# A change to a kernel

A Trainium2 kernel in raw Bass. Each change is traced through the code before it is run; then its result is given, and at the end why.

## The inputs

From the reference program:

~~~python
D_MODEL = 1024
BATCH = 1
SEQ = 256
DEPTH = 2
CHUNK = 64
N_MIXERS = 2
GLA_HEADS = 4
GLA_DK = D_MODEL // 2
GLA_DV = D_MODEL
GLA_DK_HEAD = GLA_DK // GLA_HEADS
GLA_DV_HEAD = GLA_DV // GLA_HEADS
GLA_GATE_RANK = 16
GLA_GATE_TAU = 16.0
GLA_IN_WIDTH = 2 * GLA_DK + 2 * GLA_DV + GLA_GATE_RANK
ATT_HEADS = 16
ATT_HEAD_DIM = D_MODEL // ATT_HEADS
LEFT_CHUNKS = 8
BAND = (LEFT_CHUNKS + 1) * CHUNK
MAX_REL = 128
N_REL = 2 * MAX_REL + 1
D_FF = 4 * D_MODEL
DEEPNORM_ALPHA = (2.0 * DEPTH) ** 0.25
DEEPNORM_BETA = (8.0 * DEPTH) ** -0.25
LN_EPS = 1e-5
RMS_EPS = 1e-6
NEG_INF = -1e30
N_GLA_LAYERS = (DEPTH + 1) // 2
N_ATT_LAYERS = DEPTH // 2
DEPTH_2 = 1
POOL_WIDTH = D_MODEL // 2
POOL_GROUPS = 4
POOL_GROUP_DIM = POOL_WIDTH // POOL_GROUPS
POOL_WINDOWS = (2, 4, 8, 16)
N_HEADS = 8
HEAD_DIM = 64
ATTN_WIDTH = N_HEADS * HEAD_DIM
ROT_DIM = HEAD_DIM // 4
ROPE_THETA = 500000.0
IDX_HEADS = 8
IDX_DIM = 64
TOPK_MAX = 256
Q_BLOCK = 128
N_BRANCH = 2
D_FF_2 = 2816
def setup_inputs(seed=0):
    out = dict(first_inputs(seed))
    for name, value in second_inputs(seed + 1).items():
        if name != "x":
            out[name + "_2"] = value
    return out
def setup_inputs(seed=0):
    import zlib
    import numpy as np
    out = dict(_drawn_inputs(seed))
    spreads = {}
    factors = {'gla_b_gk': 4.377,
     'gla_g_norm': 6.865,
     'att_b_in': 4.776,
     'att_rel_bias': 4.151,
     'conv_b_2': 4.264}
    for name, (base, spread) in spreads.items():
        noise = np.random.default_rng([zlib.crc32(name.encode()), seed]).standard_normal(out[name].shape)
        drawn = base * np.exp(spread * noise) if base else spread * noise
        out[name] = __import__('jax').numpy.asarray(drawn.astype(out[name].dtype))
    for name, factor in factors.items():
        out[name] = (out[name] * factor).astype(out[name].dtype)
    return out
~~~

## The kernel

This version passes the check below. Parts that the changes do not touch are left out, as marked.

~~~python
from contextlib import ExitStack
import numpy as np
import concourse.bass as bass
from concourse import mybir
F32 = mybir.dt.float32
F32R = mybir.dt.float32r
I32 = mybir.dt.int32
ACT = mybir.ActivationFunctionType
ALU = mybir.AluOpType
AX = mybir.AxisListType
P = 128
D = 1024
KT = D // P
S = 256
ST = S // P
DEPTH = 2
CHUNK = 64
NCH = S // CHUNK
GLA_H, GLA_DK, GLA_DV, GLA_RANK = 4, 128, 256, 16
ATT_H, HD = 16, 64
MAX_REL = 128
D_FF = 4096
ALPHA = (2.0 * DEPTH) ** 0.25
LN_EPS, RMS_EPS = 1e-5, 1e-6
# ... lines 25 to 27 left out
ATT2_H = 8
# ... lines 29 to 34 left out
CW = 2048
N_RAW, N_SPLIT, N_ADA_RING = 4, 2, 3
ADA_COLS = 6 * D
ADA_CHUNKS = KT * ADA_COLS // CW
# ... lines 39 to 52 left out
VEC = {}
_at = 0
for _name, _n in VEC_PARTS:
    VEC[_name] = _at
    _at += _n
N_VEC = _at
class Tok:
    def __init__(self, sem, base, loop=None, step=None):
        self.sem, self.base, self.loop, self.step = sem, base, loop, step
    def value(self, loop, i):
        if self.loop is None:
            return self.base
        step = self.step if self.step is not None else self.loop.per.get(self.sem, 0)
        if self.loop is loop:
            return self.base + step * i
        return self.base + step * (self.loop.n - 1)
# ... lines 69 to 82 left out
class Queues:
# ... lines 84 to 86 left out
        self.done = {k: sem(f"{k}_done") for k in self.items}
        self.count = {}
        self.loop = None
# ... lines 90 to 94 left out
        self.count[s] = self.count.get(s, 0) + by
        return Tok(s, self.count[s], self.loop)
    def add(self, engine, make, waits, inc=None, by=1):
        flat = []
        def spread(ws):
            for w in ws:
                if isinstance(w, (list, tuple)):
                    spread(w)
                elif w is not None:
                    flat.append(w)
        spread(waits)
        s = self.done[engine] if inc is True else inc
        tok = self.token(s, by) if s is not None else None
        self.items[engine].append((make, flat, s, by, self.loop))
        return tok
    def pe(self, make, *waits, inc=None):
        return self.add("pe", make, waits, inc)
    def act(self, make, *waits, inc=True):
        return self.add("act", make, waits, inc)
    def dve(self, make, *waits, inc=True):
        return self.add("dve", make, waits, inc)
    def pool(self, make, *waits, inc=True):
        return self.add("pool", make, waits, inc)
    def repeat(self, n, body):
        loop = Loop(n)
        marks = {k: len(v) for k, v in self.items.items()}
        self.loop = loop
        body(loop)
        self.loop = None
        for s, per in loop.per.items():
            self.count[s] += per * (n - 1)
        for k, v in self.items.items():
            inside = v[marks[k]:]
            if inside:
                v[marks[k]:] = [(loop, inside)]
    def emit(self, name, e):
        seen = {}
        def wait(w, loop):
# ... lines 133 to 137 left out
            if seen.get(id(w.sem), 0) < v:
# ... lines 139 to 158 left out
def build(nc, weights, ada, vecs, x_in, w_gk2, rel_bias, pool_w, rope, pool_count, out):
    with ExitStack() as ctx:
        def sb(name, shape, dt=F32):
            return ctx.enter_context(nc.sbuf_tensor(name, shape, dt))
        def sem(name):
            return ctx.enter_context(nc.semaphore(name))
# ... lines 165 to 167 left out
        ada_raw = [sb(f"ada_raw{i}", [P, CW]) for i in range(N_ADA_RING)]
        raw_full = [sem(f"raw_full{i}") for i in range(N_RAW)]
        hi_full = [sem(f"hi_full{i}") for i in range(N_SPLIT)]
        lo_full = [sem(f"lo_full{i}") for i in range(N_SPLIT)]
        chunk_done = sem("chunk_done")
        ada_full = [sem(f"ada_full{i}") for i in range(N_ADA_RING)]
        ada_used = sem("ada_used")
        bank_free = [sem(f"bank_free{i}") for i in range(2)]
        vec_in, x_arrived, w2_in = sem("vec_in"), sem("x_arrived"), sem("w2_in")
# ... lines 177 to 180 left out
        res = sb("res", [P, KT, S])
        dev = sb("dev", [P, KT, S])
        act_hi = sb("act_hi", [P, KT, S], F32R)
        act_lo = sb("act_lo", [P, KT, S], F32R)
        vec = sb("vec", [P, N_VEC])
        mods = [sb(f"mods{i}", [P, 48]) for i in range(DEPTH)]
        norm_scale = sb("norm_scale", [P, 2, KT])
        gate1 = sb("gate1", [P, KT])
# ... lines 189 to 196 stand in the diff
        arena_at = nc.sbuf_base
# ... lines 198 to 207 left out
        ps = ctx.enter_context(nc.psum_tensor("ps", [P, 8, 512], F32))
# ... lines 209 to 215 stand in the diff
            return vec[:, VEC[name] + n:VEC[name] + n + 1]
# ... lines 217 to 254 left out
        def products(hi, lo, wide, nk, outs, m_hi, m_lo, k0=0, ready=None, fresh=True, token_major=False):
# ... lines 256 to 275 left out
        def project(evac, act_k=KT, ready=None, wide=256, token_major=False, cols=None, m=None, nk=KT):
# ... lines 277 to 289 left out
            done = chunk_products(j, products(hi, lo, wide, nk, outs, hi_m, lo_m, ready=ready,
                                              token_major=token_major), waits=[free])
            evac(work[b].rearrange("p (n t) -> p n t", n=2), done, bank_free[b])
            return done
        def accumulate(outs, m, nk=KT, wide=256, waits=(), ready=None):
            j, hi, lo = next_chunk()
            return chunk_products(j, products(hi, lo, wide, nk, outs, *m, ready=ready), waits=waits)
        def y_tiles(first, n):
            return [(y_acc[:, first + i, :], 2 + (first + i) // 2) for i in range(n)]
        ada_state = {"n": 0}
        def ada_chunk(extra=()):
# ... lines 301 to 311 left out
            else:
                t = q.add("dve", lambda e: e.scalar_tensor_tensor(out=a, in0=ada_raw[r][:, :], scalar=c_act[:, k:k + 1],
# ... lines 314 to 319 stand in the diff
            m_ps = ps[:, 7, 0:16]
            t = None
            for n in range(16):
                t = pe(lambda e, n=n: e.matmul(ps[:, 7, n:n + P], ada_acc[:, (first + n) * P:(first + n + 1) * P],
                                               ones_sq[:, :], start=True, stop=True, skip_group_check=True),
                       *((ada_state["tok"], ada_state.get("mods"), consts, waits) if n == 0 else ()),
                       inc=True if n == 15 else None)
            b = VEC["b_ada"] + 48 * layer + first
            ada_state["mods"] = dve(lambda e: e.tensor_tensor(mods[layer][:, first:first + 16], m_ps,
                                                              vec[:, b:b + 16], ALU.add), t)
            ada_state["summed"] = t
            return ada_state["mods"]
        def mod(layer, which, n=None):
# ... lines 333 to 355 stand in the diff
        consts = consts[-1]
# ... lines 357 to 360 left out
        g_sg = ar("sg", [P, KT, S])
# ... lines 362 to 387 left out
        t = pool(lambda e: e.affine_select(out=bwd_v, in_=bwd_v, compare_op=ALU.is_gt, fill=0.0, base=0,
# ... lines 389 to 395 stand in the diff
                run = 1
# ... lines 397 to 399 left out
                if run >= 2:
                    j0 = j
                    def body(loop):
                        for u in range(4):
                            jj = j0 + u
                            size = SIZES[jj]
                            freed = Tok(lo_full[jj % 2], (jj - 4) // 2 + 1, q.loop, 2)
                            q.add("sp", lambda e, jj=jj, size=size: e.dma_start(
                                weight_raw[jj % 4][:, 0:size],
                                weights[bass.ds(loop.i * 4 + jj, 1), :, 0:size].squeeze(0)),
                                [freed], raw_full[jj % 4], 16)
                    q.repeat(run, body)
# ... lines 412 to 418 stand in the diff
                    j += 1
        queue_weight_loads()
# ... lines 421 to 433 stand in the diff
                    t = pe(lambda e, k=k: e.matmul(mean_ps, ones_d[:, :], dev[:, k, :], start=(k == 0),
# ... lines 435 to 437 left out
                cent = []
# ... lines 439 to 442 left out
            else:
                cent = [z_toks[2 * h:2 * h + 2] for h in range(4)]
            sq_t = []
# ... lines 446 to 471 stand in the diff
                        op0=ALU.mult, op1=ALU.add), y_done, x_toks[k], *free_dev))
            return out_t
        state = {}
        def layer_norm_stage(idx, y_done, gate_t, sc, sh, next_vec_t):
# ... lines 476 to 479 left out
            if sc is not None:
# ... lines 481 to 484 left out
                t2 = dve(lambda e: e.tensor_tensor(norm_scale[:, 1, :], norm_scale[:, 1, :], sh, ALU.add), t1)
# ... lines 486 to 529 stand in the diff
                                                       ALU.mult), t)
        for _ in range(KT):
            ada_chunk()
        for j in range(N_SPLIT):
# ... lines 534 to 545 stand in the diff
        project(evac_gk, wide=P, ready=ready)
# ... lines 547 to 554 left out
        gate_read = zt[-1]
# ... lines 556 to 573 left out
        def evac_to(dst, eng, scale=1.0, key=None):
            def evac(b, done, s):
                box.setdefault(key, []).append(
                    q.add("act", lambda e: e.activation(dst, b, ACT.Copy, scale=scale), [done], s) if eng == "act"
                    else q.add("dve", lambda e: e.tensor_scalar(dst, b, scale, None, ALU.mult), [done], s))
# ... lines 579 to 597 left out
        a_ps = ps[:, 2, :].rearrange("p (a t) -> p a t", a=4)
# ... lines 599 to 605 stand in the diff
            prev = gh.get(h - 1)
            for t in range(ST):
                c = slice(t * P, (t + 1) * P)
                pe(lambda e, t=t, c=c: e.matmul(a_ps[:, t, :], g_kn[:, h, c], g_q[:, h, c], start=True, stop=True,
                                                skip_group_check=True), kn_t, qf_t, gate_read, prev and prev["a"])
# ... lines 611 to 634 left out
        def gla_out(h):
# ... lines 636 to 644 left out
            for v in range(2):
                for c in range(1, NCH):
                    o_mm = pe(lambda e, v=v, c=c: e.matmul(
                        o_ps[:, v, c * CHUNK:(c + 1) * CHUNK], g_st[:, c - 1, v * P:(v + 1) * P],
# ... lines 649 to 671 stand in the diff
        for h in range(GLA_H):
            gla_scores(h)
            project(evac_g(h))
# ... lines 675 to 688 stand in the diff
            for n in range(KT // tiles):
                done = accumulate(y_tiles(n * tiles, tiles), m or (act_hi, act_lo), nk=nk, wide=wide,
                                  waits=waits if n == 0 else (), ready=ready if n == 0 else None)
                if ada_n:
# ... lines 693 to 701 stand in the diff
        def up_down(tag, ready, y_read, n_blocks, n_tiles, evac_up, buffers, in_loop=None, after_first=None, after_loop=None):
# ... lines 703 to 707 left out
                def evac(b, done, s):
                    buf[("split", p)] = evac_up(block, p, b, done, s, buf[("y", p)], buf[("split", p)])
# ... lines 710 to 751 left out
        def mlp(tag, ready, y_read, in_loop=None, after_first=None, after_loop=None):
# ... lines 753 to 771 left out
        def ada_step(k, k_col, g, extra):
            n = ada_state["n"]
            a = ada_acc[:, g * CW:(g + 1) * CW]
            landed = Tok(ada_full[n % N_ADA_RING], (n // N_ADA_RING + 1) * 16, q.loop, 16 if q.loop else None)
# ... lines 776 to 785 stand in the diff
        state["arena_free"] = everything()
        gt = gate_plus_one(0, 2)
        ready = layer_norm_stage(0, y_done, gt, mod(0, 4), mod(0, 3), ada_state["mods"])
# ... lines 789 to 802 left out
        y_done = mlp("mlp0", ready, state["z"], ada_loop, ada_first, ada_last)
# ... lines 804 to 808 left out
        ready = layer_norm_stage(1, y_done, gt, mod(1, 1), mod(1, 0), ada_state["mods"])
# ... lines 810 to 843 left out
            def turn(h):
                s, pp = s_sb[h % 2], pt_ps[h % 2]
                old = h_of.get(h - 2, {})
                for a in range(3):
                    t = pe(lambda e, a=a: e.matmul(pp[:, a, :], s[:, a * P:(a + 1) * P], ident[:, :], is_transpose=True,
                                                   start=True, stop=True, skip_group_check=True),
                           h_of[h]["scaled"], old.get("pt"), free, inc=True if a == 2 else None)
                h_of[h]["turned"] = t
                h_of[h]["pt"] = act(lambda e: e.activation(pt_sb[h % n_pt], pp, ACT.Copy), t,
                                    h_of.get(h - n_pt, {}).get("pv"), free)
# ... lines 854 to 877 left out
        arena_free = state["arena_free"]
        masked = []
        box = {}
# ... lines 881 to 887 left out
            def evac(b, done, s):
                t = act(lambda e: e.activation(dst[:, first % KT, :], b[:, 0, :], ACT.Identity,
                                               bias=v_of("att_b", first)), done, arena_free)
                t2 = q.add("act", lambda e: e.activation(dst[:, first % KT + 1, :], b[:, 1, :], ACT.Identity,
                                                         bias=v_of("att_b", first + 1)), [done, arena_free], s)
                box.setdefault("qk", []).extend([t, t2])
# ... lines 894 to 906 left out
        scores, turn, values = attention("att", at_q, at_k, at_v, ATT_H, bias1, out_tile1, at_s,
                                         [x[:, :, :] for x in at_pt], at_st, [arena_free, state["ps_free"]])
# ... lines 909 to 934 left out
        y_done = out_projection(att_ready, waits=[fr])
# ... lines 936 to 939 left out
        ready = layer_norm_stage(2, y_done, gt, mod(1, 4), mod(1, 3), ada_state["mods"])
        y_done = mlp("mlp1", ready, state["z"])
# ... lines 942 to 945 left out
        ready, _ = rms_stage("norm_mix", z)
        ar = Arena("mix")
        arena_free = state["arena_free"]
# ... lines 949 to 954 left out
        m_up = ar("up", [P, 4, S])
        m_ik = ar("ik", [P, S])
        m_iw = ar("iw", [P, ST, IDX_H])
        m_q, m_k = ar("q", [P, 4, S]), ar("k", [P, 4, S])
        m_v = ar("v", [P, ST, 512])
# ... lines 960 to 975 left out
        box = {}
        j, hi, lo = next_chunk()
# ... lines 978 to 998 left out
        done = chunk_products(j, groups, waits=[Tok(bank_free[b], w // 2)])
# ... lines 1000 to 1003 left out
        def rope_tiles(x, n, tok):
            rp = ps[:, 7, 0:n * S].rearrange("p (a t) -> p a t", a=n)
            mm = pe(lambda e: e.matmul(rp, rot_t, x, start=True, stop=True, skip_group_check=True), tok, t_tab,
                    rope_state["free"], inc=True)
            a, b = rope_tmp[0][:, 0:n, :], rope_tmp[1][:, 0:n, :]
            cb, sbb = (v.unsqueeze(1).broadcast_to([P, n, S]) for v in (cos_t, sin_t))
            t1 = dve(lambda e: e.tensor_tensor(a, x, cb, ALU.mult), tok, t_tab, rope_state["free"])
            t2 = dve(lambda e: e.tensor_tensor(b, rp, sbb, ALU.mult), mm)
            t3 = dve(lambda e: e.tensor_tensor(x, a, b, ALU.add), t1, t2)
            rope_state["free"] = [t3]
            return t3
        def evac_plain(dst, first, key, n=2):
            def evac(b, done, s):
                box.setdefault(key, []).append(q.add("act", lambda e: e.activation(
                    dst[:, first:first + n, :], b[:, 0:n, :], ACT.Copy), [done, arena_free], s))
            return evac
        background = []
        def drip(n):
            for _ in range(min(n, len(background))):
                background.pop(0)()
# ... lines 1024 to 1058 left out
        for a, cols, n in ((0, slice(0, P), P), (1, slice(P, 3 * P), S)):
# ... lines 1060 to 1076 left out
        q_t = [rope_tiles(m_q[:, 0:2, :], 2, box["q"][0])]
        drip(6)
# ... lines 1079 to 1109 stand in the diff
                           h)]
        scores, turn, values = attention(
# ... lines 1112 to 1114 left out
        def pool_group(g, first_tok):
# ... lines 1116 to 1126 left out
            t2 = dve(lambda e: e.tensor_tensor(u[:, 0:16], o[:, 0:16], u[:, 0:16], ALU.subtract), t1)
# ... lines 1128 to 1135 stand in the diff
        mix_ready, pool_mm = [], []
        for half in range(2):
# ... lines 1138 to 1147 left out
            for i in range(2):
                g = 2 * half + i
                h = rounded[i]
                t1 = dve(lambda e, g=g, i=i, mp=mp: e.tensor_scalar(rstd[:, :], mp[:, i, :], v_of("pool_scale", g), None,
                                                                    ALU.mult), rounded, prev_t)
# ... lines 1153 to 1171 stand in the diff
                done = accumulate(y_tiles(4 * n, 4), m, nk=4, wide=512, waits=waits if n == 0 else (),
# ... lines 1173 to 1179 left out
        in_done = Tok(chunk_done, stream["j"] - 4)
# ... lines 1181 to 1189 left out
        y_done = out_projection(merged_ready, waits=[prod2])
# ... lines 1191 to 1194 left out
        ready, _ = rms_stage("norm_ffn", [[z[k], keep[k]] for k in range(KT)])
        ar = Arena("conv")
        cv = [ar(f"cv{i}", [P, 2, S]) for i in range(2)]
        sig = [ar(f"sig{i}", [P, S]) for i in range(2)]
        hid_hi = [ar(f"hi{i}", [P, 1, S], F32R) for i in range(2)]
        hid_lo = [ar(f"lo{i}", [P, 1, S], F32R) for i in range(2)]
        arena_free = state["arena_free"]
        def evac_conv(block, p, b, done, s, y_tok, split_tok):
# ... lines 1203 to 1213 left out
            a = dve(lambda e: e.scalar_tensor_tensor(
                out=cv[p][:, 0, 2:S], in0=b[:, 0, 0:S - 2], scalar=col("conv_w", 0, 0), in1=cv[p][:, 0, 2:S],
                op0=ALU.mult, op1=ALU.add), t1[0])
# ... lines 1217 to 1225 stand in the diff
            return dve(lambda e: e.tensor_tensor(hid_lo[p][:, 0, :], cv[p][:, 0, :], hid_hi[p][:, 0, :].bitcast(F32),
                                                 ALU.subtract), h, t, y_tok)
        y_done = up_down("conv", ready, z, FT2, 1, evac_conv, (hid_hi, hid_lo))
        z = residual([y_done], None, [[k] for k in keep], 1.0, state["dev_free"])
        _, xs = rms_stage("norm_final", z, next_u=False)
# ... lines 1231 to 1251 left out
def _tiles(w, c0, n, k0=0, nk=KT):
    return w[k0 * P:(k0 + nk) * P, c0:c0 + n].reshape(nk, P, n).transpose(1, 0, 2).reshape(P, nk * n)
def _weights(a):
    parts = []
# ... lines 1256 to 1263 left out
        up = [_tiles(w1, 256 * i, 256) for i in range(n)]
# ... lines 1265 to 1273 left out
    w = a["w_in_2"][0]
# ... lines 1275 to 1283 stand in the diff
    w = a["w_up_2"][0]
    up = [_tiles(np.concatenate([w[:, f * P:(f + 1) * P], w[:, D_FF2 + f * P:D_FF2 + (f + 1) * P]], 1), 0, 256)
# ... lines 1286 to 1323 left out
    vec = np.concatenate([
        _cols(a["c"][0]), _cols(a["b_ada"]), _cols(a["ln_g"]), _cols(a["ln_b"]), _cols(a["gla_b_gk"][0]),
        _cols(a["gla_g_norm"][0]), _cols(a["att_b_in"][0]), _cols(a["pool_scale_2"][0]), _cols(a["norm_mix_g_2"][0]),
        _cols(a["norm_ffn_g_2"][0]), _cols(a["conv_b_2"][0]), _cols(a["conv_w_2"][0]), _cols(a["norm_final_g_2"])], 1)
    key, query = np.arange(S)[None, :], P + np.arange(P)[:, None]
    rel = np.clip(query - key, -MAX_REL, MAX_REL) + MAX_REL
    count = np.zeros((P, 4, 16), np.float32)
# ... lines 1331 to 1346 left out
~~~

## The check

Each version is built for the chip and then run in the instruction-level simulator with its race detector on. The run must end, and the outputs must be finite and agree with the reference within bounds. A version can fail by a data race, a semaphore race, a deadlock, NaN or inf, wrong values, a read of memory that it has not written, or a refusal by the build. The simulator fills memory that was never written with NaN and refuses most reads of bytes that still belong to an earlier tile.

## Change 1, to the kernel above

~~~diff
--- before.py
+++ after.py
@@ -189,8 +189,10 @@
         c_act = sb("c_act", [P, KT])
         ident = sb("ident", [P, P])
         ones_d = sb("ones_d", [P, P])
-        eps = sb("eps", [P, 2])
+        minus_half = sb("minus_half", [P, ST])
+        root = sb("root", [P, 2 * ST])
         rstd = sb("rstd", [P, S])
+        diag = rstd[:, :].rearrange("p (t n) -> p t n", t=ST)
         ones_sq = sb("ones_sq", [P, P])
         square = sb("square", [P, KT, S])
         alpha_ln = sb("alpha_ln", [P, 2, KT])
@@ -209,7 +211,7 @@
         work = [ps[:, b, :] for b in range(2)]
         y_acc = ps[:, 2:6, :].rearrange("p a (b n) -> p (a b) n", b=2)
         mean_ps = ps[:, 6, 0:S]
-        var_ps = ps[:, 7, 0:S]
+        rstd_ps = ps[:, 7, S:2 * S]
         q = Queues(nc, sem)
         pe, act, dve, pool = q.pe, q.act, q.dve, q.pool
         def v_of(name, n=0):
@@ -314,6 +316,7 @@
                                                                   in1=a, op0=ALU.mult, op1=ALU.add),
                           [landed, before], ada_used)
             ada_state["tok"] = t
+            load_ada(n + N_ADA_RING, t)
             return t
         def mods_of(layer, g, *waits):
             first = 16 * g
@@ -333,23 +336,24 @@
             if n is None:
                 return mods[layer][:, which * KT:(which + 1) * KT]
             return mods[layer][:, which * KT + n:which * KT + n + 1]
-        def queue_ada_loads():
-            for n in range(N_ADA_RING):
-                q.add("pool", lambda e, n=n: e.dma_start(ada_raw[n][:, :], ada[n]), [], ada_full[n], 16)
-            total = DEPTH * ADA_CHUNKS
-            def body(loop):
-                for u in range(N_ADA_RING):
-                    n = N_ADA_RING + u
-                    q.add("pool", lambda e, u=u: e.dma_start(
-                        ada_raw[u][:, :], ada[bass.ds(loop.i * N_ADA_RING + N_ADA_RING + u, 1), :, :].squeeze(0)),
-                        [Tok(ada_used, n - N_ADA_RING + 1, q.loop, N_ADA_RING)], ada_full[u], 16)
-            q.repeat(total // N_ADA_RING - 1, body)
+        def load_ada(n, used=None):
+            r = n % N_ADA_RING
+            if n >= DEPTH * ADA_CHUNKS:
+                return
+            if q.loop:
+                loop = q.loop
+                q.add("pool", lambda e: e.dma_start(
+                    ada_raw[r][:, :], ada[bass.ds(loop.i * N_ADA_RING + n, 1), :, :].squeeze(0)), [used],
+                    ada_full[r], 16)
+            else:
+                q.add("pool", lambda e: e.dma_start(ada_raw[r][:, :], ada[n]), [used], ada_full[r], 16)
         t_vec = q.add("sp", lambda e: e.dma_start(vec[:, :], vecs), [], vec_in, 16)
-        t_load = [t_vec, q.add("sp", lambda e: e.dma_start(res[:, :, :], x_in), [], x_arrived, 16)]
+        t_load = [t_vec, q.add("sp", lambda e: e.dma_start(res[:, :, :], x_in), [Tok(ada_used, 3)], x_arrived, 16)]
+        for n in range(N_ADA_RING):
+            load_ada(n)
         consts = [pool(lambda e: e.memset(ones_sq[:, :], 1.0)),
                   pool(lambda e: e.memset(ones_d[:, :], 1.0 / D)),
-                  pool(lambda e: e.memset(eps[:, 0:1], LN_EPS)),
-                  pool(lambda e: e.memset(eps[:, 1:2], RMS_EPS))]
+                  pool(lambda e: e.memset(minus_half[:, :], -0.5))]
         t = pool(lambda e: e.memset(ident[:, :], 0.0))
         consts.append(pool(lambda e: e.affine_select(out=ident[:, :], in_=ident[:, :], compare_op=ALU.not_equal,
                                                      fill=1.0, base=0, pattern=[[-1, P]], channel_multiplier=1), t))
@@ -389,7 +393,6 @@
                                            pattern=[[0, ST], [-1, P]], channel_multiplier=1))
         pool(lambda e: e.memset(fwd_v[0:CHUNK, :, CHUNK:P], 0.0), t)
         gla_consts = pool(lambda e: e.memset(bwd_v[CHUNK:P, :, 0:CHUNK], 0.0), t)
-        queue_ada_loads()
         def queue_weight_loads():
             j = 0
             while j < len(SIZES):
@@ -412,7 +415,7 @@
                     j += 4 * run
                 else:
                     size = SIZES[j]
-                    freed = Tok(lo_full[j % 2], (j - 4) // 2 + 1) if j >= 4 else Tok(ada_used, 3 + j)
+                    freed = Tok(lo_full[j % 2], (j - 4) // 2 + 1) if j >= 4 else Tok(ada_used, 5 + j)
                     q.add("sp", lambda e, j=j, size=size: e.dma_start(weight_raw[j % 4][:, 0:size],
                                                                       weights[j, :, 0:size]),
                           [freed], raw_full[j % 4], 16)
@@ -421,13 +424,51 @@
         def split_activation(src, n, hi, lo, *waits, free=()):
             h = act(lambda e: e.activation(hi, src, ACT.Copy), *waits, *free)
             return [h, dve(lambda e: e.tensor_tensor(lo, src, hi.bitcast(F32), ALU.subtract), h, *waits, *free)]
-        def modulate(k, src, a, b, tmp, ready, free):
-            h = act(lambda e: e.activation(act_hi[:, k, :], src, ACT.Identity, bias=b, scale=a), ready, *free)
-            t = dve(lambda e: e.tensor_scalar(tmp, src, a, b, ALU.mult, ALU.add), ready, *free)
-            lo = dve(lambda e: e.tensor_tensor(act_lo[:, k, :], tmp, act_hi[:, k, :].bitcast(F32), ALU.subtract),
-                     h, t)
-            return [h, lo]
-        def norm(eps_col, z_toks, centre, layer_vec, x_of, u_of, free):
+        def modulate(src, a, b, tmp, ready):
+            def first(k):
+                scale, bias = a(k), b(k) if b else 0.0
+                how = ACT.Identity if b else ACT.Copy
+                h = act(lambda e: e.activation(act_hi[:, k, :], src(k), how, bias=bias, scale=scale), ready(k))
+                if k % 2:
+                    t = act(lambda e: e.activation(tmp(k), src(k), how, bias=bias, scale=scale), ready(k))
+                elif b:
+                    t = dve(lambda e: e.tensor_scalar(tmp(k), src(k), scale, bias, ALU.mult, ALU.add), ready(k))
+                else:
+                    t = dve(lambda e: e.tensor_scalar(tmp(k), src(k), scale, None, ALU.mult), ready(k))
+                return [h, t]
+            def second(k, ht):
+                return dve(lambda e: e.tensor_tensor(act_lo[:, k, :], tmp(k), act_hi[:, k, :].bitcast(F32),
+                                                     ALU.subtract), ht)
+            return first, second
+        def pipelined(n, first, second, before=None):
+            out, f = [], {}
+            for k in range(n + 1):
+                if k < n:
+                    if before:
+                        before(k)
+                    f[k] = first(k)
+                if k:
+                    out.append([f[k - 1], second(k - 1, f[k - 1])])
+            return out
+        def inverse_root(tiles, toks, count, eps_value, free, bank_free_toks=()):
+            n = len(tiles)
+            for t in range(ST):
+                for k in range(n):
+                    mm = pe(lambda e, k=k, t=t: e.matmul(ps[:, 7, t * P:(t + 1) * P], tiles[k][:, t * P:(t + 1) * P],
+                                                         ones_sq[:, :], start=(k == 0 and t == 0), stop=(k == n - 1),
+                                                         skip_group_check=True),
+                            toks[k] if t == 0 else None, free if k == t == 0 else None,
+                            inc=True if (t, k) == (ST - 1, n - 1) else None)
+            m = dve(lambda e: e.tensor_scalar(root[:, 0:ST], ps[:, 7, 0:ST * P:P], 1.0 / count, eps_value, ALU.mult,
+                                              ALU.add), mm, state.get("root"))
+            p = pool(lambda e: e.tensor_tensor(root[:, 2:2 + ST], root[:, 0:ST], minus_half[:, :], ALU.pow), m, consts)
+            dg = [dve(lambda e, t=t: e.tensor_scalar(diag[:, t, :], ident[:, :], root[:, 2 + t:3 + t], None, ALU.mult),
+                      p, state.get("diag"), state.get("rstd_free")) for t in range(ST)]
+            state["root"] = dg
+            state["diag"] = pe(lambda e: e.matmul(rstd_ps, ones_sq[:, :], rstd[:, :],
+                                                  start=True, stop=True, skip_group_check=True), dg, inc=True)
+            return state["diag"]
+        def norm(eps_value, z_toks, centre, x_of, u_of, free):
             t = None
             if centre:
                 for k in range(KT):
@@ -446,26 +487,31 @@
             for h in range(4):
                 sq_t.append(act(lambda e, h=h: e.activation(square[:, 2 * h:2 * h + 2, :], dev[:, 2 * h:2 * h + 2, :],
                                                             ACT.Square), cent[h], *free))
-            for k in range(KT):
-                t = pe(lambda e, k=k: e.matmul(var_ps, ones_d[:, :], square[:, k, :], start=(k == 0),
-                                               stop=(k == KT - 1), skip_group_check=True), sq_t[k // 2],
-                       *(free if k == 0 else ()), inc=True if k == KT - 1 else None)
-            a = act(lambda e: e.activation(rstd[:, :], var_ps, ACT.Ln, bias=eps[:, eps_col:eps_col + 1]), t, *free)
-            r = act(lambda e: e.activation(rstd[:, :], rstd[:, :], ACT.Exp, scale=-0.5), a)
-            ready, used = [], []
-            for k in range(KT):
-                nt = dve(lambda e, k=k: e.tensor_tensor(dev[:, k, :], dev[:, k, :], rstd[:, :], ALU.mult), r,
-                         sq_t[k // 2], cent[k // 2])
-                ready.append(u_of(k, nt))
-                used.append(nt)
-            xs = [x_of(k, used[k]) for k in range(KT)]
+            r = inverse_root([square[:, k, :] for k in range(KT)], [sq_t[k // 2] for k in range(KT)], D,
+                             eps_value, free)
+            used = {}
+            def before(k):
+                used[k] = dve(lambda e, k=k: e.tensor_tensor(dev[:, k, :], dev[:, k, :], rstd_ps, ALU.mult), r,
+                              sq_t[k // 2], cent[k // 2])
+            if u_of:
+                first, second = u_of(lambda k: used[k])
+                ready = pipelined(KT, first, second, before)
+            else:
+                ready = []
+                for k in range(KT):
+                    before(k)
+            state["rstd_read"] = used[KT - 1]
+            xs = [x_of(k, used[k]) for k in range(KT)] if x_of else []
             return ready, xs
         def residual(y_done, gate, x_toks, scale_x, free_dev):
             out_t = []
             for k in range(KT):
                 if gate is None:
-                    out_t.append(dve(lambda e, k=k: e.tensor_tensor(dev[:, k, :], y_acc[:, k, :], res[:, k, :], ALU.add),
-                                     y_done, x_toks[k], *free_dev))
+                    if k % 2 == 0:
+                        t = dve(lambda e, k=k: e.tensor_tensor(dev[:, k:k + 2, :], y_acc[:, k:k + 2, :],
+                                                               res[:, k:k + 2, :], ALU.add),
+                                y_done, x_toks[k], x_toks[k + 1], *free_dev)
+                    out_t.append(t)
                 else:
                     out_t.append(dve(lambda e, k=k: e.scalar_tensor_tensor(
                         out=dev[:, k, :], in0=y_acc[:, k, :], scalar=gate[:, k:k + 1], in1=res[:, k, :],
@@ -486,44 +532,38 @@
                 t3 = dve(lambda e: e.tensor_scalar(alpha_ln[:, 0, :], lg, ALPHA, None, ALU.mult), *w)
                 t4 = dve(lambda e: e.tensor_scalar(alpha_ln[:, 1, :], lb, ALPHA, None, ALU.mult), *w)
                 vt = [t, t2, t3, t4]
-                def u_of(k, nt):
-                    return modulate(k, dev[:, k, :], norm_scale[:, 0, k:k + 1], norm_scale[:, 1, k:k + 1],
-                                    square[:, k, :], [nt, *vt], [])
+                def u_of(used):
+                    return modulate(lambda k: dev[:, k, :], lambda k: norm_scale[:, 0, k:k + 1],
+                                    lambda k: norm_scale[:, 1, k:k + 1], lambda k: square[:, k, :],
+                                    lambda k: [used(k), vt])
                 def x_of(k, nt):
                     return act(lambda e: e.activation(res[:, k, :], dev[:, k, :], ACT.Identity,
                                                       bias=alpha_ln[:, 1, k:k + 1], scale=alpha_ln[:, 0, k:k + 1]),
                                nt, z[k], *vt)
-                ready, xs = norm(0, z, True, None, x_of, u_of, state["ps_free"])
+                ready, xs = norm(LN_EPS, z, True, x_of, u_of, state["ps_free"])
             else:
                 def x_only(k, nt):
                     return act(lambda e: e.activation(res[:, k, :], dev[:, k, :], ACT.Identity,
                                                       bias=vec[:, b0 + k:b0 + k + 1], scale=vec[:, g0 + k:g0 + k + 1]),
                                nt, z[k])
-                ready, xs = norm(0, z, True, None, x_only, lambda k, nt: None, state["ps_free"])
+                ready, xs = norm(LN_EPS, z, True, x_only, None, state["ps_free"])
             state["x"] = xs
             state["z"] = z
-            state["dev_free"] = xs + [x for r in ready if r for x in r]
+            state["dev_free"] = [xs, ready, state["rstd_read"]]
             state["norm_scale_free"] = state["dev_free"]
             state["ps_free"] = state["dev_free"]
             return ready
         def rms_stage(vname, z, next_u=True):
-            def u_of(k, nt):
-                if not next_u:
-                    return None
-                h = act(lambda e: e.activation(act_hi[:, k, :], dev[:, k, :], ACT.Copy, scale=v_of(vname, k)), nt)
-                t = dve(lambda e: e.tensor_scalar(square[:, k, :], dev[:, k, :], v_of(vname, k), None, ALU.mult), nt)
-                return [h, dve(lambda e: e.tensor_tensor(act_lo[:, k, :], square[:, k, :],
-                                                         act_hi[:, k, :].bitcast(F32), ALU.subtract), h, t)]
+            def u_of(used):
+                return modulate(lambda k: dev[:, k, :], lambda k: v_of(vname, k), None, lambda k: square[:, k, :], used)
             def x_of(k, nt):
-                if next_u:
-                    return None
                 return act(lambda e: e.activation(res[:, k, :], dev[:, k, :], ACT.Copy, scale=v_of(vname, k)), nt)
-            ready, xs = norm(1, z, False, None, x_of, u_of, state["ps_free"])
+            ready, xs = norm(RMS_EPS, z, False, None if next_u else x_of, u_of if next_u else None, state["ps_free"])
             if next_u:
-                state["dev_free"] = [x for r in ready for x in r]
+                state["dev_free"] = [ready, state["rstd_read"]]
                 state["ps_free"] = state["dev_free"]
             return ready, xs
-        e_c = act(lambda e: e.activation(c_act[:, :], vec[:, VEC["c"]:VEC["c"] + KT], ACT.Exp, scale=-1.0), t_load)
+        e_c = act(lambda e: e.activation(c_act[:, :], vec[:, VEC["c"]:VEC["c"] + KT], ACT.Exp, scale=-1.0), t_vec)
         t = dve(lambda e: e.tensor_scalar(c_act[:, :], c_act[:, :], 1.0, None, ALU.add), e_c)
         t = dve(lambda e: e.reciprocal(c_act[:, :], c_act[:, :]), t)
         ada_state["c"] = dve(lambda e: e.tensor_tensor(c_act[:, :], c_act[:, :], vec[:, VEC["c"]:VEC["c"] + KT],
@@ -534,12 +574,13 @@
             split(j)
         mt = mods_of(0, 0)
         t = dve(lambda e: e.tensor_scalar(norm_scale[:, 0, :], mod(0, 1), 1.0, None, ALU.add), mt)
-        ready = [modulate(k, res[:, k, :], norm_scale[:, 0, k:k + 1], mod(0, 0, k), square[:, k, :], [t, t_load], [])
-                 for k in range(KT)]
-        state["x"] = [act(lambda e, k=k: e.activation(res[:, k, :], res[:, k, :], ACT.Copy, scale=ALPHA), *ready[k])
+        first, second = modulate(lambda k: res[:, k, :], lambda k: norm_scale[:, 0, k:k + 1], lambda k: mod(0, 0, k),
+                                 lambda k: square[:, k, :], lambda k: [t, t_load])
+        ready = pipelined(KT, first, second)
+        state["x"] = [act(lambda e, k=k: e.activation(res[:, k, :], res[:, k, :], ACT.Copy, scale=ALPHA), ready[k])
                       for k in range(KT)]
         state["dev_free"], state["ps_free"] = [], []
-        state["norm_scale_free"] = [x for r in ready for x in r]
+        state["norm_scale_free"] = ready
         box = {}
         def evac_gk(b, done, s):
             box["gk"] = q.add("act", lambda e: e.activation(g_gk[:, :], b[:, 0, :], ACT.Copy), [done], s)
@@ -599,7 +640,6 @@
         ket_ps = ps[:, 3, 0:2 * P].rearrange("p (a t) -> p a t", a=2)
         u_ps = ps[:, 4:6, :].rearrange("p a (b n) -> p (a b) n", b=2)
         o_ps = ps[:, 6, :].rearrange("p (v t) -> p v t", v=2)
-        ms_ps = ps[:, 7, 0:S]
         U_AT = (0, 2, 1)
         gh = {}
         def gla_scores(h):
@@ -649,23 +689,18 @@
                         g_q[:, h, c * CHUNK:(c + 1) * CHUNK], start=False, stop=False, skip_group_check=True),
                         gh[h]["st"], inc=True if (v, c) == (1, NCH - 1) else None)
             sq = act(lambda e: e.activation(square[:, 0:2, :], o_ps, ACT.Square), o_mm, prev and prev["ms"],
-                     [x for r in ready for x in r])
-            for v in range(2):
-                ms = pe(lambda e, v=v: e.matmul(ms_ps, ones_d[:, :], square[:, v, :], start=(v == 0), stop=(v == 1),
-                                                skip_group_check=True), sq, prev and prev["r1"], ada_state["mods"],
-                        inc=True if v else None)
-            r = act(lambda e: e.activation(rstd[:, :], ms_ps, ACT.Ln, bias=eps[:, 1:2], scale=float(D // GLA_DV)),
-                    ms, prev and prev["og"])
-            r2 = act(lambda e: e.activation(rstd[:, :], rstd[:, :], ACT.Exp, scale=-0.5), r)
+                     ready)
+            ms = inverse_root([square[:, v, :] for v in range(2)], [sq, sq], GLA_DV, RMS_EPS,
+                              [prev and prev["r1"], ada_state["mods"], gate_read])
+            r1 = act(lambda e: e.activation(rstd[:, :], rstd_ps, ACT.Copy), ms, prev and prev["og"])
             og = dve(lambda e: e.tensor_tensor(dev[:, 2 * h:2 * h + 2, :], o_ps,
-                                               rstd[:, :].unsqueeze(1).broadcast_to([P, 2, S]), ALU.mult), r2)
-            gh[h].update(o_mm=o_mm, ms=ms, r1=r, og=og)
+                                               rstd[:, :].unsqueeze(1).broadcast_to([P, 2, S]), ALU.mult), r1)
+            state["rstd_free"] = og
+            gh[h].update(o_mm=o_mm, ms=ms, r1=r1, og=og)
         def evac_g(n):
             def evac(b, done, s):
                 sg = g_sg[:, 2 * n:2 * n + 2, :]
-                t = act(lambda e: e.activation(sg, b, ACT.Exp, scale=-1.0), done)
-                t = dve(lambda e: e.tensor_scalar(sg, sg, 1.0, None, ALU.add), t)
-                t = dve(lambda e: e.reciprocal(sg, sg), t)
+                t = act(lambda e: e.activation(sg, b, ACT.Sigmoid), done)
                 box.setdefault("sg", []).append(
                     q.add("dve", lambda e: e.tensor_tensor(sg, sg, b, ALU.mult), [t, done], s))
             return evac
@@ -675,14 +710,15 @@
             ada_chunk()
             gla_out(h)
         in_done = Tok(chunk_done, stream["j"])
-        mods_of(0, 1, gh[GLA_H - 1]["r1"])
-        out_ready = []
-        for k in range(KT):
-            h = k // 2
-            t = dve(lambda e, k=k: e.scalar_tensor_tensor(out=dev[:, k, :], in0=dev[:, k, :], scalar=v_of("g_norm", k),
-                                                          in1=g_sg[:, k, :], op0=ALU.mult, op1=ALU.mult),
-                    gh[h]["og"], box["sg"])
-            out_ready.append(split_activation(dev[:, k, :], k, act_hi[:, k, :], act_lo[:, k, :], t, free=[in_done]))
+        def gated(k):
+            return dve(lambda e: e.scalar_tensor_tensor(out=dev[:, k, :], in0=dev[:, k, :], scalar=v_of("g_norm", k),
+                                                        in1=g_sg[:, k, :], op0=ALU.mult, op1=ALU.mult),
+                       gh[k // 2]["og"], box["sg"])
+        def rounded(k):
+            t = gated(k)
+            return [t, act(lambda e: e.activation(act_hi[:, k, :], dev[:, k, :], ACT.Copy), t, in_done)]
+        out_ready = pipelined(KT, rounded, lambda k, ht: dve(lambda e: e.tensor_tensor(
+            act_lo[:, k, :], dev[:, k, :], act_hi[:, k, :].bitcast(F32), ALU.subtract), ht, in_done))
         y_free = [gh[GLA_H - 1]["st"], gh[GLA_H - 1]["a"], gh[GLA_H - 1]["ket"]]
         def out_projection(ready, ada_n=0, m=None, nk=KT, wide=256, waits=()):
             tiles = wide // P
@@ -693,9 +729,10 @@
                     ada_chunk()
             return done
         y_done = out_projection(out_ready, ada_n=1, waits=y_free)
-        mt = mods_of(0, 2)
-        state["dev_free"] = [x for r in out_ready for x in r]
-        state["ps_free"] = [gh[GLA_H - 1]["og"], gh[GLA_H - 1]["r1"], ada_state["mods"], *state["dev_free"]]
+        mods_of(0, 1, gh[GLA_H - 1]["r1"])
+        mods_of(0, 2)
+        state["dev_free"] = out_ready
+        state["ps_free"] = [gh[GLA_H - 1]["og"], gh[GLA_H - 1]["r1"], ada_state["mods"], state["dev_free"]]
         def everything():
             return [Tok(q.done[k], q.count[q.done[k]]) for k in ("act", "dve", "pe", "pool")
                     if q.count.get(q.done[k])] + [Tok(chunk_done, stream["j"])]
@@ -776,10 +813,14 @@
             ada_state["n"] += 1
             r = n % N_ADA_RING
             if k == 0:
-                return q.add("dve", lambda e: e.tensor_scalar(a, ada_raw[r][:, :], c_act[:, 0:1], None, ALU.mult),
-                             [landed, extra], ada_used)
-            return q.add("dve", lambda e: e.scalar_tensor_tensor(out=a, in0=ada_raw[r][:, :], scalar=k_col(), in1=a,
-                                                                 op0=ALU.mult, op1=ALU.add), [landed, extra], ada_used)
+                t = q.add("dve", lambda e: e.tensor_scalar(a, ada_raw[r][:, :], c_act[:, 0:1], None, ALU.mult),
+                          [landed, extra], ada_used)
+            else:
+                t = q.add("dve", lambda e: e.scalar_tensor_tensor(out=a, in0=ada_raw[r][:, :], scalar=k_col(), in1=a,
+                                                                  op0=ALU.mult, op1=ALU.add), [landed, extra],
+                          ada_used)
+            load_ada(n + N_ADA_RING, t)
+            return t
         def gate_plus_one(layer, which):
             return dve(lambda e: e.tensor_scalar(gate1[:, :], mod(layer, which), 1.0, None, ALU.add),
                        ada_state["mods"], state.get("z"))
@@ -1079,31 +1120,24 @@
         project(evac_plain(m_k, 2, "k"))
         q_t.append(rope_tiles(m_q[:, 2:4, :], 2, box["q"][1]))
         drip(5)
-        for n in range(2):
-            def evac_v2(b, done, s, n=n):
-                box.setdefault("v", []).append(q.add("act", lambda e: e.activation(
-                    m_v[:, :, n * 256:(n + 1) * 256], b, ACT.Copy), [done, arena_free], s))
-            project(evac_v2, token_major=True, cols=256)
-            q_t.append(rope_tiles(m_k[:, 2 * n:2 * n + 2, :], 2, box["k"][n]))
-            drip(6)
-        for n in range(2):
-            project(evac_plain(m_up, 2 * n, "up"))
-            drip(6)
+        gates_t = []
+        gate_free = state["dev_free"]
+        def evac_gate(n):
+            def evac(b, done, s):
+                g = (dev if n < 4 else square)[:, (2 * n) % KT:(2 * n) % KT + 2, :]
+                gates_t.append(q.add("act", lambda e: e.activation(g, b, ACT.Sigmoid), [done, gate_free], s))
+            return evac
+        for n in range(8):
+            project(evac_gate(n))
+            if n < 2:
+                q_t.append(rope_tiles(m_k[:, 2 * n:2 * n + 2, :], 2, box["k"][n]))
+            drip(4)
         drip(99)
         t = dve(lambda e: e.tensor_scalar(m_mask[:, :], m_score[:, :], TAKEN / 2, NEG, ALU.is_gt, ALU.mult),
                 top_state["t"], arena_free)
         mask_t = [pool(lambda e, cols=cols, n=n, a=a: e.affine_select(
             out=m_mask[:, cols], in_=m_mask[:, cols], compare_op=ALU.is_ge, fill=NEG, base=a * P,
             pattern=[[-1, n]], channel_multiplier=1), t) for a, cols, n in ((0, slice(0, P), P), (1, slice(P, 3 * P), S))]
-        gates_t = []
-        gate_free = state["dev_free"]
-        def evac_gate(n):
-            def evac(b, done, s):
-                g = (dev if n < 4 else square)[:, (2 * n) % KT:(2 * n) % KT + 2, :]
-                t = q.add("act", lambda e: e.activation(g, b, ACT.Exp, scale=-1.0), [done, gate_free], s)
-                t = dve(lambda e: e.tensor_scalar(g, g, 1.0, None, ALU.add), t)
-                gates_t.append(dve(lambda e: e.reciprocal(g, g), t))
-            return evac
         def out_tile2(n, o, toks):
             h = act(lambda e: e.activation(m_o_hi[:, n, :], o, ACT.Copy), toks, iq_done, up_done)
             return [h, dve(lambda e: e.tensor_tensor(m_o_lo[:, n, :], o, m_o_hi[:, n, :].bitcast(F32), ALU.subtract),
@@ -1128,8 +1162,10 @@
             t3 = dve(lambda e: e.scalar_tensor_tensor(out=u[:, 16:S], in0=a[:, 16:S], scalar=1.0 / POOL_WINDOWS[g],
                                                       in1=u[:, 16:S], op0=ALU.mult, op1=ALU.subtract), t)
             return [t2, t3]
+        for n in range(2):
+            project(evac_plain(m_up, 2 * n, "up"))
         pool_tmp = ar("pool_tmp", [P, S])
-        pooled, prev_t = [], [box["up"], arena_free]
+        pooled, prev_t = [], [box["up"], arena_free, state["diag"]]
         for g in range(4):
             prev_t = pool_group(g, prev_t)
             pooled.append(prev_t)
@@ -1153,19 +1189,30 @@
                 prev_t = dve(lambda e, g=g: e.tensor_tensor(m_mix_lo[:, g, :], rstd[:, :],
                                                             m_mix_hi[:, g, :].bitcast(F32), ALU.subtract), h, t1, arena_free)
                 mix_ready.append([h, prev_t])
+        state["rstd_free"] = prev_t
         up_done = [pool_mm, [x for r in mix_ready for x in r]]
         att2_ready = []
-        for n in range(8):
+        def keep_tile(t):
+            if t:
+                att2_ready.append(t)
+        for n in range(2):
+            def evac_v2(b, done, s, n=n):
+                box.setdefault("v", []).append(q.add("act", lambda e: e.activation(
+                    m_v[:, :, n * 256:(n + 1) * 256], b, ACT.Copy), [done, arena_free], s))
             if n == 0:
                 scores(0, q_t)
-            if n + 1 < ATT2_H:
-                scores(n + 1, q_t)
-            project(evac_gate(n))
-            turn(n)
-            if n:
-                t = values(n - 1, [box["v"], up_done])
-                att2_ready += [t] if t else []
-        att2_ready.append(values(7, box["v"]))
+            scores(2 * n + 1, q_t)
+            project(evac_v2, token_major=True, cols=256)
+            turn(2 * n)
+            scores(2 * n + 2, q_t)
+            turn(2 * n + 1)
+        for h in range(4, ATT2_H):
+            if h + 1 < ATT2_H:
+                scores(h + 1, q_t)
+            keep_tile(values(h - 4, [box["v"], up_done]))
+            turn(h)
+        for h in range(4, ATT2_H):
+            keep_tile(values(h, box["v"]))
         y_free = everything()
         def accumulate_all(m, ready, waits):
             for n in range(2):
@@ -1217,9 +1264,7 @@
             bb = q.add("dve", lambda e: e.scalar_tensor_tensor(
                 out=cv[p][:, 1, 2:S], in0=b[:, 1, 0:S - 2], scalar=col("conv_w", 1, 0), in1=cv[p][:, 1, 2:S],
                 op0=ALU.mult, op1=ALU.add), [t1[1]], s)
-            ex = act(lambda e: e.activation(sig[p][:, :], cv[p][:, 0, :], ACT.Exp, scale=-1.0), a, split_tok)
-            t = dve(lambda e: e.tensor_scalar(sig[p][:, :], sig[p][:, :], 1.0, None, ALU.add), ex)
-            t = dve(lambda e: e.reciprocal(sig[p][:, :], sig[p][:, :]), t)
+            t = act(lambda e: e.activation(sig[p][:, :], cv[p][:, 0, :], ACT.Sigmoid), a, split_tok)
             t = dve(lambda e: e.tensor_tensor(cv[p][:, 0, :], cv[p][:, 0, :], sig[p][:, :], ALU.mult), t, a)
             t = dve(lambda e: e.tensor_tensor(cv[p][:, 0, :], cv[p][:, 0, :], cv[p][:, 1, :], ALU.mult), t, bb)
             h = act(lambda e: e.activation(hid_hi[p][:, 0, :], cv[p][:, 0, :], ACT.Copy), t, y_tok)
@@ -1275,9 +1320,11 @@
     o_pool, o_q, o_k, o_v, o_iq, o_ik, o_iw, o_g = 0, 512, 1024, 1536, 2048, 2560, 2624, 2632
     ik = w[:, o_ik:o_ik + HD]
     parts.append(_tiles(np.concatenate([ik, ik, w[:, o_iw:o_iw + IDX_H]], 1), 0, 2 * HD + IDX_H))
-    for o in (o_iq, o_q, o_k, o_v, o_pool):
+    for o in (o_iq, o_q, o_k):
         parts += [_tiles(w, o + c, 256) for c in (0, 256)]
     parts += [_tiles(w, o_g + c, 256) for c in range(0, 2 * D, 256)]
+    for o in (o_pool, o_v):
+        parts += [_tiles(w, o + c, 256) for c in (0, 256)]
     for name in ("w_pool_proj_2", "w_attn_proj_2"):
         parts += [_tiles(a[name][0], c, 512, 0, 4) for c in (0, 512)]
     parts += [_tiles(a["w_out_2"][0], c, 256) for c in range(0, D, 256)]
~~~

### Trace

**Step 1. Hunks in order.**
- `eps` gives way to `minus_half` [128,2], `root` [128,4] and `diag`, a view of `rstd`.
- `var_ps` (bank 7, 0:256) gives way to `rstd_ps` (bank 7, 256:512).
- Ada loads move from a Pool loop into `load_ada(n + 3, t)` after each chunk, also inside `ada_step`'s loop.
- The x load waits for `ada_used` 3, and weights 0–3 wait for 5–8.
- `modulate` is split into two phases and `pipelined` is added.
- `inverse_root` replaces Ln/Exp in `norm` and `gla_out`.
- `residual` without a gate works on pairs of tiles.
- Exp/add/reciprocal becomes Sigmoid in three places.
- `mods_of(0, 1)` moves after the out projection.
- In the mixer, gates come first, then up and pool, then v. Turns 0–3 precede `values(0)`.
- Host weight parts are reordered.

**Step 2. Start-up order: can SP and Pool block each other?** SP holds vec, then x on `Tok(ada_used, 3)`, then weights on 5, 6, 7, 8. `e_c` now waits only for `t_vec`, so `c_act` does not need x. Loads 0–2 have no wait. Chunk 0 then releases load 3, chunk 4 releases load 7, and so on. Eight chunks are traced by `for _ in range(KT)` before the first `split(j)`, so `ada_used` reaches 8 without a weight. A wait for 9 would hang; the largest is 5+3=8.

**Step 3. Ada ring.** Load n+3 writes slot n%3 and waits for `t`, the very read of that slot. Chunk n+3 waits for `ada_full[r]` at (n//3+2)*16. Only one DMA is outstanding per slot, so the sharing of one semaphore that the Trainium skill warns of (DMA page) does not arise.

In the loop, `used` is a token of that loop, base + per·i. The row is `loop.i * 3 + n`, and `landed` steps 16 per trip, which means three chunks a trip. The total is 2·24 = 48 rows. `n >= 48` is tested only for the first trip's n. With k=0 in `ada_first` (24–26), k=1..6 in the loop and k=7 in `ada_last` (45–47), the last trip reads rows 45–47. Were k=7 in the loop, rows 48–50 would be touched. The trip count is in left-out lines; the first/loop/last split fits 1+6+1=8. This stays an open point.

**Step 4. `inverse_root` values and written bits.** Each matmul takes [128 features, 128 tokens] against ones, giving token sums in column blocks 0:128 and 128:256 of bank 7. `start` is set only at t=0, k=0. That clears the bits of the whole bank, so t=1, k=0 finds columns 128:256 clear and overwrites, and later k adds. The Trainium skill (PSUM) states exactly this rule for disjoint columns.

`ps[:, 7, 0:256:128]` yields [128,2]. The scalars 1/count and eps follow, then power −0.5. `ident*root` per t and a ones matmul give root[n,t] on every partition. For GLA, count 256 replaces scale D/256 over a mean of D, which is the same number.

**Step 5. Legality.** The pow instruction runs on Pool with SBUF `root` and `minus_half`, so Pool touches no PSUM. Whether Pool takes pow in this form the Trainium skill does not say; nothing printed contradicts it. `minus_half` is written under `consts`, and `p` waits for `consts`. `ident` comes under the same token, and dg follows `p`. The DVE product `dev * rstd_ps` has one PSUM input.

**Step 6. Hazards on `root`, `rstd` and bank 7.** `m` waits for the last dg, and `p` waits for `m`. dg waits for `state["diag"]`, the PE read of `rstd`, and for `rstd_free`. In GLA, r1 (ACT) overwrites `rstd` after ms, og reads it, and the next dg waits for og.

The next head's first matmul waits for prev r1, the last reader of bank 7. In `norm`, does any PE write to bank 7 overtake `used[7]`? The next projections wait for `ready`, which reaches used[k] for every k through `first`. Where `ready` is empty, `ps_free` carries `rstd_read`. The pool stage uses `rstd` as scratch and gains `state["diag"]`; its last read is recorded in `state["rstd_free"] = prev_t`.

**Step 7. `modulate` and nested lists.** At k=0 `before` sets used[0], then `first(0)`; at k=1, `first(1)` then `second(0)`; at k=8 only `second(7)`. `ready` has eight entries `[[h, t], lo]`, and `spread` flattens them. Odd k writes `square` on ACT after used(k), which follows all PE reads of `square` through r. `lo` waits for both. The ALPHA copy of `res` waits for `ready[k]`, covering both readers. In the final norms, `u_of` None leaves `ready` empty.

**Step 8. `mods_of(0, 1)` moved.** It reads `ada_acc` columns 2048:4096; the out projection's chunks go to the third group, and the old order already had the second group complete. Gate columns 16..23 are read by `gate_plus_one` on the last mods token, and `mods_of(0, 2)` waits for the earlier one.

**Step 9. Mixer weights.** Host order is ik, iq, q, k, 8 gates, pool, v. The device order is q/k, `project(evac_gate(n))` eight times, `m_up` twice, v twice. They match, with equal sizes.

Gates write `dev`/`square` earlier, after `gate_free`, which covers norm readers. Do rope or top-k temporaries live there? Left-out lines decide; `pool_group` shows `rstd` and `pool_tmp`.

**Step 10. Attention pipeline.** Order: scores 0, 1, turn 0, scores 2, turn 1, scores 3, turn 2, scores 4, turn 3, scores 5, values 0, turn 4, …, scores 7, values 2, turn 6, values 3, turn 7, values 4–7. `s_sb[h % 2]`: scores(h) always follows turn(h−2), good. `pt_sb[h % n_pt]`: turn(2) with n_pt=2 would find no "pv" for head 0 and overwrite unread data. With n_pt=4, turn(4) follows values(0), exact. The allocation is left out; the code distinguishes `n_pt` from the fixed `% 2` beside it, and the lag of four matches a ring of four. Later values lack `up_done`, but PE waited for it at values(0), and `out_tile2` repeats it.

**Step 11. Sigmoid and residual.** `evac_g`: DVE waits for t before reading the bank ACT read. `evac_conv`: sig waits for a and `split_tok`; the product waits for t. Residual pairs wait for x_toks[k] and [k+1]; y_acc pair is one bank.

**Step 12. Weighing.** No printed line carries a fault. The riskiest new access is the shared `rstd`/bank 7 in `inverse_root`, closed by `p, state.get("diag"), state.get("rstd_free")`. Residual doubts are `n_pt`, loop trips, and hidden users of `dev`/`square`. The forecast is that it passes.

Verdict before the run: it passes the check (chance of passing: 77 in 100).

### Result

The version passed the check.

## Why change 1 passed

A near version deadlocked:

~~~text
DeadlockException: Deadlock detected!
simulate(): machine quiescent with 13 timeline(s) still parked — deadlock:
  Core 0: DVE waits for PL, PL waits for DVE.
  The program has branches, so an instruction said to be still to come may never run.
  Core 0: DVE is stuck at I-7464 (TensorScalarPtr, kernel.py:463): pool_done (Sem129) is 15 and must be >= 16. PL I-9393 (TensorTensor, kernel.py:462) would add 1, but comes 5 instructions after I-9570, where PL is stuck; 30 more instructions would add to it.
  Core 0: PL is stuck at I-9570 (FusedRegOps, just before kernel.py:345): ada_used (Sem112) is 17 and must be >= 18. DVE I-7484 (TensorScalarPtr, kernel.py:315) would add 1, but comes 12 inst
~~~

From that version to this one:

~~~diff
--- before.py
+++ after.py
@@ -317,4 +317,5 @@
                           [landed, before], ada_used)
             ada_state["tok"] = t
+            load_ada(n + N_ADA_RING, t)
             return t
         def mods_of(layer, g, *waits):
@@ -336,17 +337,19 @@
                 return mods[layer][:, which * KT:(which + 1) * KT]
             return mods[layer][:, which * KT + n:which * KT + n + 1]
-        def queue_ada_loads():
-            for n in range(N_ADA_RING):
-                q.add("pool", lambda e, n=n: e.dma_start(ada_raw[n][:, :], ada[n]), [], ada_full[n], 16)
-            total = DEPTH * ADA_CHUNKS
-            def body(loop):
-                for u in range(N_ADA_RING):
-                    n = N_ADA_RING + u
-                    q.add("pool", lambda e, u=u: e.dma_start(
-                        ada_raw[u][:, :], ada[bass.ds(loop.i * N_ADA_RING + N_ADA_RING + u, 1), :, :].squeeze(0)),
-                        [Tok(ada_used, n - N_ADA_RING + 1, q.loop, N_ADA_RING)], ada_full[u], 16)
-            q.repeat(total // N_ADA_RING - 1, body)
+        def load_ada(n, used=None):
+            r = n % N_ADA_RING
+            if n >= DEPTH * ADA_CHUNKS:
+                return
+            if q.loop:
+                loop = q.loop
+                q.add("pool", lambda e: e.dma_start(
+                    ada_raw[r][:, :], ada[bass.ds(loop.i * N_ADA_RING + n, 1), :, :].squeeze(0)), [used],
+                    ada_full[r], 16)
+            else:
+                q.add("pool", lambda e: e.dma_start(ada_raw[r][:, :], ada[n]), [used], ada_full[r], 16)
         t_vec = q.add("sp", lambda e: e.dma_start(vec[:, :], vecs), [], vec_in, 16)
         t_load = [t_vec, q.add("sp", lambda e: e.dma_start(res[:, :, :], x_in), [Tok(ada_used, 3)], x_arrived, 16)]
+        for n in range(N_ADA_RING):
+            load_ada(n)
         consts = [pool(lambda e: e.memset(ones_sq[:, :], 1.0)),
                   pool(lambda e: e.memset(ones_d[:, :], 1.0 / D)),
@@ -391,5 +394,4 @@
         pool(lambda e: e.memset(fwd_v[0:CHUNK, :, CHUNK:P], 0.0), t)
         gla_consts = pool(lambda e: e.memset(bwd_v[CHUNK:P, :, 0:CHUNK], 0.0), t)
-        queue_ada_loads()
         def queue_weight_loads():
             j = 0
@@ -812,8 +814,12 @@
             r = n % N_ADA_RING
             if k == 0:
-                return q.add("dve", lambda e: e.tensor_scalar(a, ada_raw[r][:, :], c_act[:, 0:1], None, ALU.mult),
-                             [landed, extra], ada_used)
-            return q.add("dve", lambda e: e.scalar_tensor_tensor(out=a, in0=ada_raw[r][:, :], scalar=k_col(), in1=a,
-                                                                 op0=ALU.mult, op1=ALU.add), [landed, extra], ada_used)
+                t = q.add("dve", lambda e: e.tensor_scalar(a, ada_raw[r][:, :], c_act[:, 0:1], None, ALU.mult),
+                          [landed, extra], ada_used)
+            else:
+                t = q.add("dve", lambda e: e.scalar_tensor_tensor(out=a, in0=ada_raw[r][:, :], scalar=k_col(), in1=a,
+                                                                  op0=ALU.mult, op1=ALU.add), [landed, extra],
+                          ada_used)
+            load_ada(n + N_ADA_RING, t)
+            return t
         def gate_plus_one(layer, which):
             return dve(lambda e: e.tensor_scalar(gate1[:, :], mod(layer, which), 1.0, None, ALU.add),
~~~

The easiest place to break was the order of the Pool queue. The change puts `ALU.pow` on Pool, and DVE's `dg` waits for it. Ada loads share that queue, and each after the first three waits for a DVE chunk. The Trainium skill calls the VectorE and GpSimd queues strict FIFO.

The passing code queues `load_ada(n + N_ADA_RING, t)` directly after the chunk that frees the slot. Any load ahead of a pow therefore waits only for a DVE chunk traced before that pow's `dg`, so the printed dependencies between DVE and Pool point backward.

The near version kept `queue_ada_loads()`, with its whole load loop ahead of every pow. Its message closes a cycle. DVE I-7464 needs `pool_done` 16 and finds 15. PL I-9393, which would add 1, stands after I-9570, where PL is stuck. I-9570 needs `ada_used` 18 and finds 17. DVE I-7484, which would add 1, is behind I-7464. By the hunk headers, the near version's lines here stand two above those of the passing file, so kernel.py:462 is the pow (I-9393), kernel.py:463 the `dg` scalar product (I-7464), and kernel.py:345 the load in `queue_ada_loads()`.

The message pins the cycle, and the rule also comes from the skill page. In the kernel before the change, the printed norm code put no Pool instruction between DVE steps, so the early load loop could only delay later Pool work.

On a chip. No chip run of this version is shown, and a pass in the simulator leaves that open.

The trace in hindsight. The pass was forecast without the decisive check. Step 2 and Step 3 pair loads with chunks and weights, but no step places the pow against the loads on the Pool queue. Step 12 names `rstd` and bank 7 as the riskiest access instead.

Step 6 is false in one case: "Where `ready` is empty, `ps_free` carries `rstd_read`". For `norm_final`, `next_u=False` skips that assignment; no later norm is printed. Step 9's "`pool_group` shows `rstd` and `pool_tmp`" is not borne out by the print: the shown lines of `pool_group` name only `u`, `o` and `a`, `rstd` is seen in the loop over `half`, and `pool_tmp` is only allocated.

Step 2's "A wait for 9 would hang" is not run and not shown by the printed lines. Steps 3, 8, 9 and 10 lean on left-out lines for the trip split, the second ada group, hidden users of `dev` and `square`, and `n_pt`. The pass settles these for the simulator, along with the build accepting pow on Pool (Step 5).

To carry over. When a change puts compute on a queue that also issues waiting DMAs, list that queue in order and check that each wait ahead of the new instruction is met by work that does not itself come after that instruction's consumer.
